# A change to a kernel

A Trainium2 kernel in raw Bass. Each change is traced through the code before it is run; then its result is given, and at the end why.

## The inputs

From the reference program:

~~~python
D_MODEL = 1024
BATCH = 1
SEQ = 256
DEPTH = 1
GLA_HEADS = 4
GLA_DK = 64
GLA_DV = 128
GLA_RANK = 16
GLA_TAU = 16.0
GLA_CHUNK = 64
MOBA_HEADS = 8
MOBA_HD = 64
MOBA_BLOCK = 256
MOBA_TOPK = 3
MOBA_QCHUNK = 64
ROPE_THETA = 10000.0
MIX_WIDTH = GLA_HEADS * GLA_DV + MOBA_HEADS * MOBA_HD
IN_SPLITS = (GLA_HEADS * GLA_DK, GLA_HEADS * GLA_DK, GLA_HEADS * GLA_DV, GLA_HEADS * GLA_DV,
             GLA_RANK, MOBA_HEADS * MOBA_HD, MOBA_HEADS * MOBA_HD, MOBA_HEADS * MOBA_HD)
IN_WIDTH = sum(IN_SPLITS)
PEER_HEADS = 8
PEER_NKEYS = 128
PEER_N = PEER_NKEYS * PEER_NKEYS
PEER_QDIM = 256
PEER_TOPK = 16
PEER_TOKCHUNK = 128
EPS = 1e-6
DEPTH_2 = 2
PLE_DIM = 256
BLOCK = 128
SB_HEADS = 8
SB_DIM = 64
SB_WIDTH = SB_HEADS * SB_DIM
HG_HEADS = 4
HG_DK = 128
HG_DV = 128
HG_QK = HG_HEADS * HG_DK
HG_V = HG_HEADS * HG_DV
HG_CHUNK = 64
AB_SPLITS = [SB_WIDTH] * 3 + [HG_QK] * 2 + [HG_V] * 2
AB_IN = sum(AB_SPLITS)
AB_OUT = SB_WIDTH + HG_V
SW_HEADS = 16
SW_KV_HEADS = 4
def setup_inputs(seed=0):
    out = dict(first_inputs(seed))
    for name, value in second_inputs(seed + 1).items():
        if name != "x":
            out[name + "_2"] = value
    return out
def setup_inputs(seed=0):
    import zlib
    import numpy as np
    out = dict(_drawn_inputs(seed))
    spreads = {}
    factors = {'gla_b_alpha': 2.838,
     'gla_out_norm_w': 4.944,
     'moba_q_norm_w': 8.0,
     'moba_k_norm_w': 8.0,
     'mix_scale': 5.554,
     'norm2_w': 25.589,
     'mix_norm_2': 3.925,
     'hg_out_norm_2': 7.07,
     'q_norm_2': 8.0,
     'k_norm_2': 8.0,
     'sinks_2': 64.0,
     'ffn_norm_2': 3.456,
     'ffn_conv_b_2': 3.612,
     'ple_norm_2': 64.0,
     'rel_bias_2': 4.992}
    for name, (base, spread) in spreads.items():
        noise = np.random.default_rng([zlib.crc32(name.encode()), seed]).standard_normal(out[name].shape)
        drawn = base * np.exp(spread * noise) if base else spread * noise
        out[name] = __import__('jax').numpy.asarray(drawn.astype(out[name].dtype))
    for name, factor in factors.items():
        out[name] = (out[name] * factor).astype(out[name].dtype)
    return out
~~~

## The kernel

This version passes the check below. Parts that the changes do not touch are left out, as marked.

~~~python
from contextlib import ExitStack
import numpy as np
import concourse.bass as bass
from concourse import mybir
F32 = mybir.dt.float32
F32R = mybir.dt.float32r
U32 = mybir.dt.uint32
ALU = mybir.AluOpType
ACT = mybir.ActivationFunctionType
AX = mybir.AxisListType.X
P = 128
D = 1024
S = 256
TT = S // P
KC = D // P
EPS = 1e-6
NEG = -1e30
GH, GDK, GDV, GRANK, CH = 4, 64, 128, 16, 64
HD = 64
PH, NKEYS, TOPK = 8, 128, 16
UNITS = TT * PH
SWH, SWKV, WIN, NBUCK = 16, 4, 128, 32
DFF = 2816
FT = DFF // P
LEVELS = [1, 2, 4, 8, 16, 32]
BANK = 512
PLAN = [("vecs", 1), ("norm0_0", 2), ("norm0_1", 2), ("win", 2), ("gr", 1), ("conv", 1), ("relb", 1),
# ... lines 28 to 36 left out
        ("hg_O", 2),
# ... lines 38 to 48 stand in the diff
_at = 0
for _name, _n in PLAN:
    J[_name], N[_name] = _at, _n
    _at += _n
END = {k: J[k] + N[k] for k in J}
def tile_job(name, n, t):
    if name == "win":
# ... lines 56 to 70 stand in the diff
    return J["score"] if m == 0 else J["score_rest"] + m - 1
def shape_constants():
# ... lines 73 to 75 left out
    cols, at = [], {}
# ... lines 77 to 87 left out
    half = HD // 2
# ... lines 89 to 115 left out
def build(nc, a, out, at):
    ctx = ExitStack()
    with ctx:
        sems = {}
        def sem(name):
            if name not in sems:
                sems[name] = ctx.enter_context(nc.semaphore(name))
            return sems[name]
        def sb(name, shape, dt=F32):
            return ctx.enter_context(nc.sbuf_tensor(name, shape, dt))
        SLOT, HALF = 4096, 2048
        O_RAW, O_HI, O_LO, O_SCR, O_XN, O_X, O_T, O_PROJ, O_A, O_B, O_END = np.cumsum(
# ... lines 128 to 130 left out
        def place(name, shape, col, dt=F32):
            return nc.alloc_sbuf_tensor_at(name, shape, dt, offset=base + 4 * col)
        RAW = place("weights_raw", [P, 2 * SLOT], O_RAW)
# ... lines 134 to 136 left out
        SCR = place("scratch", [P, 4096], O_SCR)
        XN = place("x_norm", [P, TT, D], O_XN)
        X = place("x_res", [P, TT, D], O_X)
        T = place("work_t", [P, KC * S], O_T)
        X_BOTH = place("x_normT", [P, O_B + 2048 + KC * S - O_T], O_T, F32R)
        XHI = X_BOTH[:, 0:KC * S].rearrange("p (c t) -> p c t", c=KC)
        UP_TOKENS = XN[:, 0, :]
        XN_PLE = place("x_norm_ple", [P, TT, D], O_SCR)
        XLO = X_BOTH[:, O_B + 2048 - O_T:].rearrange("p (c t) -> p c t", c=KC)
        PROJ = place("proj", [P, 7168], O_PROJ)
# ... lines 147 to 151 left out
        A = place("work_a", [P, 4096], O_A)
# ... lines 153 to 155 left out
        C = sb("consts", [P, sum(n for _, n in at.values())])
        VEC = sb("vec_cols", [P, 72])
        CONV = sb("conv_cols", [P, 2, 4 * 2 * FT])
        GAIN = sb("gain_rows", [P, 2 * GDV + 4 * HD])
# ... lines 160 to 166 stand in the diff
            return C[:, o:o + n]
# ... lines 168 to 173 left out
        def root_col(t):
            return SS[:, 2 + t:3 + t]
        PAIRS = (0, 1, 2, 3)
        MIX_PAIRS = {0: PAIRS, 1: PAIRS, 2: PAIRS}
        LB_GAIN, HG_GAIN = GAIN[:, 0:GDV], GAIN[:, GDV:2 * GDV]
        QK_GAIN = [GAIN[:, 2 * GDV + n * HD:2 * GDV + (n + 1) * HD] for n in range(4)]
        proj_in = PROJ[:, 0:6144].rearrange("p (t n) -> p t n", t=TT)
        proj_ab = PROJ[:, 0:7168].rearrange("p (t n) -> p t n", t=TT)
        proj_c = PROJ[:, 0:3072].rearrange("p (t n) -> p t n", t=TT)
        BIAS = PROJ[:, 3072:7168].rearrange("p (h s) -> p h s", h=SWH)
        KDUP = A[:, 3072:4096].rearrange("p (t h d n) -> p t h d n", t=TT, h=SWKV, d=2)
        KZT = B[:, 0:2048].rearrange("p (v t) -> p v t", v=8)
# ... lines 186 to 195 stand in the diff
        LEV = SCR[:, 3328:4096].rearrange("p (l t) -> p l t", l=6)
# ... lines 197 to 278 left out
        pe_done, evac_done = sem("pe_done"), sem("evac_done")
# ... lines 280 to 285 left out
        def cols512(m, c0, n=512):
# ... lines 287 to 293 left out
        C_ORDER = [2, 0, 1]
        RING = 4
        UP_BODIES = FT // RING
        def halves(n):
            return (2 * n, 2 * n + 1)
# ... lines 299 to 324 left out
        for name, n, h, src in PIECES:
# ... lines 326 to 360 left out
        def split_lo(eng, name, n):
            w = pieces[name, n]
            eng.wait_ge(raw_loaded[w.r], w.landed)
            eng.wait_ge(hi_ready[w.h], w.count)
            eng.tensor_tensor(w.lo[:, :], w.raw[:, :], w.hi[:, :].bitcast(F32), ALU.subtract).then_inc(lo_ready[w.h], 1)
        def window_stats(block, t):
            ss, rs, n = ((8, 56, 8), (104, 72, 8), (40, 48, 4))[block]
            return SS[:, ss + n * t:ss + n * (t + 1)], SS[:, rs + n * t:rs + n * (t + 1)]
        def ATT(u):
            return SS[:, 8 + 24 * (u % 2):32 + 24 * (u % 2)]
        block = ctx.enter_context(nc.Block())
# ... lines 372 to 487 left out
        def _(pool):
            def split(name, n):
                w = pieces[name, n]
                pool.wait_ge(raw_loaded[w.r], w.landed)
                pool.wait_ge(hi_ready[w.h], w.count)
                for c0 in range(0, HALF, BANK):
                    c = slice(c0, c0 + BANK)
                    ins = pool.tensor_tensor(w.lo[:, c], w.raw[:, c], w.hi[:, c].bitcast(F32), ALU.subtract)
                ins.then_inc(lo_ready[w.h], 1)
# ... lines 497 to 582 left out
            for l in range(2):
                for n in range(2, RING):
                    split(f"up{l}", n)
                def hidden(i, tiles):
                    for q in range(tiles):
# ... lines 588 to 593 left out
                        pool.wait_ge(sem("hidden_full"), i * RING + (FT * l + q + 1))
                        pool.wait_ge(sem("hidden_hi_ready"), i * RING + (FT * l + q + 1))
                        pool.tensor_tensor(lo, g, hi.bitcast(F32), ALU.subtract).then_inc(sem("hidden_ready"), 1)
# ... lines 597 to 600 left out
                    split(f"gate{l}", p)
# ... lines 602 to 615 stand in the diff
            def link(ins):
                own[0] += 1
# ... lines 618 to 627 stand in the diff
                    act.wait_ge(pe_done, j + n + 1)
                    if col is None:
                        ins = act.copy(XHI[:, 2 * m:2 * m + 2, :], PS[:, (j + n) % 8, :].rearrange("p (c t) -> p c t", c=2))
                    for c in range(0 if col is None else 2):
                        f = 2 * m + c
                        ins = nc.scalar.activation(XHI[:, f, :], PS[:, (j + n) % 8, c * S:(c + 1) * S], ACT.Copy,
                                                   scale=VEC[:, col + f:col + f + 1])
                    ins.then_inc(sem("x_hi_ready"), 1)
            def sqrt_table():
                nc.scalar.activation(SS[:, 94:95], eps_col, ACT.Sqrt)
# ... lines 638 to 658 left out
                act.wait_ge(sem("norm_rstd"), root_of)
# ... lines 660 to 674 left out
            def split(name, n):
                split_hi(act, act.copy, name, n)
# ... lines 677 to 705 left out
            act.wait_ge(evac_done, END["gla_cum"])
            nc.scalar.activation(gE, gB_, ACT.Exp).then_inc(sem("g_exp"), 1)
            nc.scalar.activation(gB_, gB_, ACT.Exp, scale=-1.0).then_inc(sem("g_exp"), 1)
            nc.scalar.activation(gS, gS, ACT.Exp).then_inc(sem("g_exp"), 1)
            act.wait_ge(evac_done, END["gla_dec"])
            nc.scalar.activation(DEC, gDECR, ACT.Exp).then_inc(sem("g_exp"), 1)
            moba_root(1)
            for p in halves(5):
                split("win", p)
# ... lines 715 to 721 stand in the diff
                act.wait_ge(sem("att_max"), u + 1)
                for h in range(8):
# ... lines 724 to 738 stand in the diff
            weights_out(J["mb_P0"], 0)
            exp_unit(1)
# ... lines 741 to 754 left out
            def residual_norm(k, name, between):
                sqrt_table()
                norm_root(k, 0, *(added(tile_job(name, n, 0)) for n in range(2)))
                norm_hi(k, 0)
                for piece in between:
                    split(*piece)
                norm_root(k, 1, *(added(tile_job(name, n, 1)) for n in range(2)))
                norm_hi(k, 1)
# ... lines 763 to 945 left out
                act.wait_ge(sem("norm_rstd"), roots[4 + 3 * l, t])
                nc.scalar.activation(GATE[:, t, n * BANK:(n + 1) * BANK], PS[:, j % 8, :], ACT.Sigmoid,
                                     scale=root_col(t)).then_inc(evac_done, 1)
            def act_ple(l, k):
# ... lines 950 to 969 left out
                if l == 0:
# ... lines 971 to 974 left out
                    norm_root(5, 1, (sem("ple_added"), 3), (sem("ple_added"), 4))
# ... lines 976 to 992 stand in the diff
                    act.wait_ge(evac_done, j + m)
                    for par in range(2):
                        d = KZT[:, 4 * m:4 * m + 4, :].rearrange("p (c h) t -> p c h t", h=2)[:, :, par, :]
# ... lines 996 to 1025 stand in the diff
        def _(v):
            own, counts = [0], {}
            def step(ins, s=None, wait=True):
                s = s or "dve_chain"
                counts[s] = counts.get(s, 0) + 1
                ins.then_inc(sem(s), 1)
                if wait:
                    v.wait_ge(sem(s), counts[s])
            def bank(j):
                v.wait_ge(pe_done, j + 1)
                return PS[:, j % 8, :]
            def freed(ins, j, wait=False):
                ins.then_inc(evac_done, 1)
                if wait:
                    v.wait_ge(evac_done, j + 1)
            def bc(ap, n, axis=2):
                x = ap.unsqueeze(axis)
                shape = list(x.shape)
                shape[axis] = n
                return x.broadcast_to(shape)
# ... lines 1046 to 1067 left out
            hi_no = [0]
            def x_lo(j, col=None, pairs=PAIRS):
                v.wait_ge(evac_done, j)
                for n, m in enumerate(pairs):
                    src = bank(j + n)
                    hi_no[0] += 1
                    v.wait_ge(sem("x_hi_ready"), hi_no[0])
# ... lines 1075 to 1077 left out
                    for c in range(0 if col is None else 2):
                        f = 2 * m + c
                        ins = nc.vector.scalar_tensor_tensor(out=XLO[:, f, :], in0=src[:, c * S:(c + 1) * S],
                                                             scalar=VEC[:, col + f:col + f + 1],
                                                             in1=XHI[:, f, :].bitcast(F32), op0=ALU.mult, op1=ALU.subtract)
# ... lines 1083 to 1091 stand in the diff
                for half in parts:
                    j = J[f"norm{k}_{t}"] + half
                    src = bank(j)
# ... lines 1095 to 1104 left out
            def evac_cols(name, n, dst, behind=None, order=None, between={}):
                for m in range(n):
# ... lines 1107 to 1115 left out
                    if behind and m in behind:
                        v.wait_ge(evac_done, j + 1)
                        behind[m]()
                v.wait_ge(evac_done, j + 1)
# ... lines 1120 to 1127 stand in the diff
                norm_lo(k, 0)
                if behind:
                    split_lo(v, *behind)
                residual(tile_job(name, 1, 1), 1, 1)
                norm_rstd(1)
                if last:
                    split_lo(v, *last)
            step(nc.vector.memset(SS[:, 95:96], EPS), "eps_ready")
            freed(nc.vector.tensor_copy(VEC[:, :], bank(J["vecs"])[:, 0:72]), J["vecs"], wait=True)
            for t in range(TT):
                norm_rstd(t)
            v.wait_ge(sem("norm_rstd"), rstd_no[0])
# ... lines 1140 to 1209 left out
            def head_norm(first_job, gates, dst, between=None):
                for t in range(TT):
                    freed(nc.vector.tensor_copy(OUTN[:, t], bank(first_job + t)), first_job + t, True)
                    step(nc.vector.tensor_tensor(SQ[:, t], OUTN[:, t], OUTN[:, t], ALU.mult), wait=(t == 1))
# ... lines 1214 to 1217 left out
                reciprocal_root(SS[:, 16:24], SS[:, 16:24])
                for t in range(TT):
# ... lines 1220 to 1226 stand in the diff
                st = ATT(u)
                v.wait_ge(evac_done, j)
                for m in range(8 // per):
                    src = bank(j + m).rearrange("p (h s) -> p h s", h=per)
                    d = PB[u % 2][:, m * BANK:(m + 1) * BANK].rearrange("p (h s) -> p h s", h=per)
                    freed(nc.vector.scalar_tensor_tensor(out=d, in0=src, scalar=HD ** -0.5, in1=add(m * per, per, cols),
# ... lines 1233 to 1245 stand in the diff
                v.wait_ge(sem("att_exp"), u + 1)
# ... lines 1247 to 1255 stand in the diff
                src = bank(jo).rearrange("p (h n) -> p h n", h=8)
                freed(nc.vector.tensor_tensor(dst.rearrange("p (h n) -> p h n", h=8), src, bc(den, HD), ALU.mult), jo, True)
# ... lines 1258 to 1467 left out
            v.wait_ge(sem("norm_rstd"), rstd_no[0])
# ... lines 1469 to 1569 left out
            head_norm(J["hg_O"], hg, XN[:, :, 512:1024], lambda: split_lo(v, "about", 1))
# ... lines 1571 to 1578 stand in the diff
                    for q in range(tiles):
                        if more is None or i or q >= 2:
                            v.wait_ge(sem("low_copied"), i * RING + ((FT - 2) * l + q - 1))
# ... lines 1582 to 1584 left out
                        if more is None:
                            w = pieces[f"up{l}", (q - 1) % RING]
                            v.wait_ge(hi_ready[w.h], i + (w.count + (1 if q else 0)))
                            nc.vector.tensor_tensor(w.lo[:, :], w.raw[:, :], w.hi[:, :].bitcast(F32),
                                                    ALU.subtract).then_inc(lo_ready[w.h], 1)
# ... lines 1590 to 1621 left out
            def vec_ple(l, k):
# ... lines 1623 to 1630 left out
                src = bank(j).rearrange("p (c t) -> p c t", c=2)
                step(nc.vector.tensor_copy(PHI[:, :, :], src))
                freed(nc.vector.tensor_tensor(PLO[:, :, :], src, PHI[:, :, :].bitcast(F32), ALU.subtract), j)
                split_lo(v, f"gate{l}", 3)
# ... lines 1635 to 1717 stand in the diff
            def bank(j):
                if j >= 8:
                    pe.wait_ge(evac_done, j - 7)
                return PS[:, j % 8, :]
            def spin(j, n, cols=S):
                b = bank(j)
                for _ in range(n):
                    pe.matmul(b[:, 0:cols], ident, C[:, 0:cols], start=True, stop=True)
            def transposes(j, blocks):
                b = bank(j)
                for n, src in enumerate(blocks):
                    ins = pe.transpose(b[:, n * P:(n + 1) * P], src, ident)
                ins.then_inc(pe_done, 1)
# ... lines 1731 to 1764 left out
            def split_weights(name, n, c):
# ... lines 1766 to 1772 stand in the diff
                    if half and between:
                        between()
# ... lines 1775 to 1801 stand in the diff
                    behind()
# ... lines 1803 to 1808 left out
            pe.transpose(PS[:, J["vecs"], 0:72], VROW[0:72, :], ident[0:72, 0:72]).then_inc(pe_done, 1)
# ... lines 1810 to 1869 left out
            def qk_T(j, sources):
                for m in range(len(sources) // 2):
                    transposes(j + m, [sources[2 * m + c](t) for c in range(2) for t in range(TT)])
            def columns(proj, c0, n):
                return [lambda t, c=c: proj[:, t, c0 + c * P:c0 + (c + 1) * P] for c in range(n)]
# ... lines 1875 to 1884 left out
            def attention_T(u, jp, t):
                pe.wait_ge(sem("att_exp"), u + 1)
                for m in range(2 * (t + 1)):
                    transposes(jp + m, [PB[u % 2][:, (4 * m + n) * P:(4 * m + n + 1) * P] for n in range(4)])
            def attended(jp, jo, t, values, weight=lambda b: PT[:, b, :]):
                nk = t + 1
                pe.wait_ge(evac_done, jp + 2 * nk)
                b = bank(jo)
                for h in range(8):
                    for k in range(nk):
                        ins = pe.matmul(b[:, h * HD:(h + 1) * HD], weight(h * nk + k), values(k, h),
                                        start=(k == 0), stop=(k == nk - 1))
                ins.then_inc(pe_done, 1)
# ... lines 1898 to 2123 left out
            def up_tokens(l, p, t):
                hi, lo = split_weights(f"up{l}", p, KC)
                b = bank(J[f"up{l}"] + 2 + 4 * t + p)
                pe.wait_ge(evac_done, END[f"norm{(3, 6)[l]}_{t}"])
                for c in range(KC):
                    ins = product(b[:, 0:S], xs(c, slice(t * P, (t + 1) * P)), (hi[:, c, :], lo[:, c, :]),
                                  c == 0, c == KC - 1)
                ins.then_inc(sem("up_tokens_done"), 1)
# ... lines 2132 to 2192 left out
            def ple(l, k):
# ... lines 2194 to 2198 left out
                def proj(t):
# ... lines 2200 to 2202 left out
                    for m in range(2):
                        cols = slice(m * BANK, (m + 1) * BANK)
# ... lines 2205 to 2212 left out
                    norm_T(5, 0)
# ... lines 2214 to 2266 stand in the diff
        'mix_scale', 'w_out', 'norm2_w', 'peer_w_query', 'peer_subkeys', 'peer_u', 'peer_v', 'p_2', 'mix_norm_2',
# ... lines 2268 to 2287 left out
~~~

## The check

Each version is built for the chip and then run in the instruction-level simulator with its race detector on. The run must end, and the outputs must be finite and agree with the reference within bounds. A version can fail by a data race, a semaphore race, a deadlock, NaN or inf, wrong values, a read of memory that it has not written, or a refusal by the build. The simulator fills memory that was never written with NaN and refuses most reads of bytes that still belong to an earlier tile.

## Change 1, to the kernel above

~~~diff
--- before.py
+++ after.py
@@ -38,11 +38,11 @@
         ("mix1", 4), ("about", 3), ("norm3_0", 2), ("about_last", 1), ("norm3_1", 2), ("up0", 2 * FT),
         ("down0_0", 2), ("norm4_0", 2), ("down0_1", 2), ("pT0", 1), ("gate0_first", 1), ("norm4_1", 2), ("gate0_mid", 1),
         ("proj0_0", 2), ("gate0", 2), ("norm5_0", 2), ("proj0_1", 2),
-        ("norm5_1", 2), ("c_first", 1), ("c", 3), ("sw_K", 2), ("c_2", 1), ("sw_Q0", 2), ("c_2b", 1),
-        ("sw_L0", 2), ("sw_L1", 4), ("sw_P0", 2), ("sw_O0", 1), ("sw_Q1", 2), ("sw_P1", 4), ("sw_L2", 2), ("sw_L3", 4),
-        ("sw_P2", 2), ("sw_O1", 1), ("sw_P3", 4), ("sw_O2", 1), ("mix2", 2), ("sw_O3", 1), ("mix2b", 2)]
-SW_UNITS = 4
-PLAN += [("cout", 3), ("norm6_0", 2), ("cout_last", 1), ("norm6_1", 2), ("up1", 2 * FT),
+        ("norm5_1", 2), ("c_first", 1), ("c_0b", 1), ("c_1", 1), ("sw_K", 2), ("c_2", 1), ("sw_Q00", 1), ("c_1b", 1), ("sw_Q10", 1),
+        ("sw_L0", 2), ("sw_L1", 2), ("sw_Q01", 1), ("c_2b", 1), ("sw_P0", 2), ("sw_L2", 4), ("sw_P1", 2), ("sw_Q11", 1), ("sw_O0", 2),
+        ("sw_L3", 4), ("sw_O1", 2), ("sw_P2", 4), ("mix2_0", 2), ("sw_O2", 2), ("cout_00", 1), ("sw_P3", 4), ("sw_O3", 2),
+        ("mix2_1", 2), ("cout_10", 1), ("cout_01", 1), ("norm6_0", 2), ("cout_11", 1), ("norm6_1", 2)]
+PLAN += [("up1", 2 * FT),
          ("down1_0", 2), ("norm7_0", 2), ("down1_1", 2), ("pT1", 1), ("gate1_first", 1), ("norm7_1", 2), ("gate1_mid", 1),
          ("proj1_0", 2), ("gate1", 2), ("proj1_1", 2)]
 J, N = {}, {}
@@ -56,15 +56,15 @@
         if n in (1, 5):
             return (J[f"win_{n}"], J[f"win_{n}b"])[t]
         return t + (J["win"] if n == 0 else J["win_2"] if n == 2 else J["win_3"] + 2 * (n - 3))
-    if name in ("wout", "about", "cout"):
+    if name == "cout":
+        return J[f"cout_{n}{t}"]
+    if name in ("wout", "about"):
         return J[name + "_last"] if n == t == 1 else J[name] + 2 * t + n
     if name == "ab":
         return J[f"ab_{n}b"] if t and f"ab_{n}b" in J else J[f"ab_{n}"] + t
     if name.startswith("gate"):
         return (J[name + "_first"], J[name + "_mid"], J[name], J[name] + 1)[2 * t + n]
-    if n == 2:
-        return J["c_2b"] if t else J["c_2"]
-    return J[name + "_first"] if n == t == 0 else J[name] + 2 * n + t - 1
+    return J[(("c_first", "c_0b"), ("c_1", "c_1b"), ("c_2", "c_2b"))[n][t]]
 def query_job(m):
     return J[f"query_{m}"] if m < 3 else J["query_rest"] + m - 3
 def score_job(m):
@@ -160,7 +160,7 @@
         ALB = sb("alpha_bias", [P, GH * GDK])
         SINK = sb("sink_rows", [P, SWH])
         NEG_SINK = sb("neg_sink_rows", [P, SWH])
-        SS = sb("stats", [P, 120])
+        SS = sb("stats", [P, 184])
         PS = ctx.enter_context(nc.psum_tensor("ps", [P, 8, BANK], F32))
         def const(name):
             o, n = at[name]
@@ -186,10 +186,15 @@
         QT = SCR[:, 2048:4096].rearrange("p (v t) -> p v t", v=8)
         PB = [A[:, 0:2048], SCR[:, 0:2048]]
         PT = A[:, 2048:4096].rearrange("p (b t) -> p b t", t=P)
-        def window_weights(u, b, n=1):
-            o = b % 8 * P
-            cols = proj_c[:, b // 8, o:o + n * P] if u % 2 else A[:, 2048 + o:2048 + o + n * P]
-            return cols.rearrange("p (b t) -> p b t", t=P)
+        WIN_V = proj_c[:, :, 1024:1024 + SWKV * (HD + 1)].rearrange("p t (h n) -> p t h n", n=HD + 1)
+        WIN_K = SCR[:, 1024:1536].rearrange("p (t h n) -> p t h n", t=TT, h=SWKV)
+        WIN_SQ = {(0, 0): SCR[:, 512:768], (0, 1): SCR[:, 768:1024], (1, 0): A[:, 0:512], (2, 0): A[:, 512:1024],
+                  (1, 1): A[:, 1024:1536], (2, 1): SCR[:, 0:512]}
+        WIN_PB = [A[:, 0:1024], A[:, 1024:2048], SCR[:, 0:2048], A[:, 2048:4096]]
+        WIN_PT = [x.rearrange("p (b t) -> p b t", t=P) for x in (proj_c[:, 0, 0:1024], XN[:, 1, :], A[:, 0:2048], SCR[:, 0:2048])]
+        K_GAIN = SCR[:, 1536:1536 + HD]
+        def win_stats(u):
+            return SS[:, 120 + 16 * u:128 + 16 * u], SS[:, 128 + 16 * u:136 + 16 * u]
         M0, M1, M2 = (ROWS[:, n * SLOT:(n + 1) * SLOT] for n in (1, 3, 5))
         ST = M1[:, 0:1536].rearrange("p (c h v) -> p c h v", c=3, h=4)
         KSC = M1[:, 1536:3072].rearrange("p (c n) -> p c n", c=3)
@@ -602,14 +607,10 @@
                 split(f"gate{l}", 2)
                 split(f"proj{l}", 0)
                 if l == 0:
-                    for p in range(0, 4, 2):
+                    for p in (0, 2, 5):
                         split("c", p)
-                    pool.wait_ge(sem("att_max"), TT + 1)
-                    split("cout", 0)
-                    pool.wait_ge(evac_done, END["sw_O0"])
-                    split("cout", 1)
-                    pool.wait_ge(sem("att_max"), TT + 3)
-                    split("cout", 2)
+                    for p in range(3):
+                        split("cout", p)
         @block.scalar
         def _(act):
             own = [0]
@@ -618,10 +619,10 @@
                 ins.then_inc(sem("act_chain"), 1)
                 act.wait_ge(sem("act_chain"), own[0])
             root_no, rstd = [0], sem("root_done")
-            def root(dst, src, n):
+            def root(dst, src, n, eps=None):
                 root_no[0] += 1
                 act.wait_ge(sem("sumsq_ready"), root_no[0])
-                nc.scalar.activation(dst, src, ACT.Sqrt, bias=eps_col, scale=1.0 / n).then_inc(rstd, 1)
+                nc.scalar.activation(dst, src, ACT.Sqrt, bias=eps_col if eps is None else eps, scale=1.0 / n).then_inc(rstd, 1)
             def x_hi(j, col=None, pairs=PAIRS, jobs=(0, 1, 2, 3)):
                 for n in jobs:
                     m = pairs[n]
@@ -715,7 +716,7 @@
             act.wait_ge(evac_done, tile_job("win", 4, 1) + 1)
             nc.scalar.activation(proj_in[:, :, 1024:1536], proj_in[:, :, 1024:1536], ACT.Silu).then_inc(sem("silu_gate"), 1)
             att_no = [0]
-            def exp_unit(t, sink=None):
+            def exp_unit(t):
                 u, cols = att_no[0], (t + 1) * P
                 att_no[0] += 1
                 neg_max = ATT(u)[:, 8:16]
@@ -724,15 +725,11 @@
                     w = PB[u % 2][:, h * cols:(h + 1) * cols]
                     ins = nc.scalar.activation(w, w, ACT.Exp, bias=neg_max[:, h:h + 1])
                 ins.then_inc(sem("att_exp"), 1)
-                if sink:
-                    act.wait_ge(sem("sink_ready"), u - TT + 1)
-                    nc.scalar.activation(ATT(u)[:, 0:8], ATT(u)[:, 0:8], ACT.Exp).then_inc(sem("sink_exp"), 1)
-            def weights_out(j, t, u=None):
+            def weights_out(j, t, dst=PT):
                 for m in range(2 * (t + 1)):
                     act.wait_ge(pe_done, j + m + 1)
                     act.wait_ge(evac_done, j + m)
-                    dst = PT[:, 4 * m:4 * m + 4, :] if u is None else window_weights(u, 4 * m, 4)
-                    act.copy(dst, PS[:, (j + m) % 8, :].rearrange("p (b t) -> p b t", b=4)).then_inc(evac_done, 1)
+                    act.copy(dst[:, 4 * m:4 * m + 4, :], PS[:, (j + m) % 8, :].rearrange("p (b t) -> p b t", b=4)).then_inc(evac_done, 1)
             for p in halves(0):
                 split("wout", p)
             exp_unit(0)
@@ -976,17 +973,21 @@
                     split("c", 3)
             act_ffn(0, 3, "about")
             act_ple(0, 4)
-            def window_roots(block):
-                for t in range(TT):
-                    root(*window_stats(block, t)[::-1], HD)
-            def window_root(block, t):
-                root(*window_stats(block, t)[::-1], HD)
-            def window_columns(j, n, dst):
-                for m in range(n):
-                    act.wait_ge(pe_done, j + m + 1)
-                    act.wait_ge(evac_done, j + m)
-                    act.copy(dst[:, 2 * m:2 * m + 2, :],
-                             PS[:, (j + m) % 8, :].rearrange("p (c t) -> p c t", c=2)).then_inc(evac_done, 1)
+            def exp_table():
+                nc.scalar.activation(SS[:, 94:95], eps_col, ACT.Exp)
+            def window_squares(m, t):
+                j = tile_job("c", m, t)
+                act.wait_ge(pe_done, j + 1)
+                sq = WIN_SQ[m, t]
+                nc.scalar.activation(sq, PS[:, j % 8, 0:sq.shape[1]], ACT.Square).then_inc(sem("window_squared"), 1)
+            def window_root(m, t):
+                root(*window_stats((2, 0, 1)[m], t)[::-1], HD, SS[:, 88 + t:89 + t])
+            def window_queries(block, t):
+                j = J[f"sw_Q{block}{t}"]
+                act.wait_ge(pe_done, j + 1)
+                act.wait_ge(evac_done, j)
+                act.copy(QT[:, 4 * block:4 * block + 4, t * P:(t + 1) * P],
+                         PS[:, j % 8, :].rearrange("p (c t) -> p c t", c=4)).then_inc(evac_done, 1)
             def window_key_pairs(j):
                 for m in range(2):
                     act.wait_ge(pe_done, j + m + 1)
@@ -996,30 +997,60 @@
                         ins = nc.scalar.activation(d, PS[:, (j + m) % 8, :].rearrange("p (c t) -> p c t", c=2), ACT.Copy,
                                                    scale=const("head_rows")[:, par:par + 1])
                     ins.then_inc(evac_done, 1)
-            for t in range(TT):
-                window_root(2, t)
-            for p in range(4, 6):
-                split("c", p)
-            for t in range(TT):
-                window_root(0, t)
+            def window_exp(u):
+                sink_exp, neg_max = win_stats(u)
+                cols = (u // 2 + 1) * P
+                act.wait_ge(sem("window_max"), u + 1)
+                for h in range(8):
+                    w = WIN_PB[u][:, h * cols:(h + 1) * cols]
+                    ins = nc.scalar.activation(w, w, ACT.Exp, bias=neg_max[:, h:h + 1])
+                ins.then_inc(sem("window_exp"), 1)
+                act.wait_ge(sem("sink_ready"), u + 1)
+                nc.scalar.activation(sink_exp, sink_exp, ACT.Exp).then_inc(sem("sink_exp"), 1)
+            def window_weights(u):
+                weights_out(J[f"sw_P{u}"], u // 2, WIN_PT[u])
+            def window_hi(t):
+                for half in range(2):
+                    j = J[f"mix2_{t}"] + half
+                    act.wait_ge(pe_done, j + 1)
+                    act.copy(XHI[:, 4 * half:4 * half + 4, t * P:(t + 1) * P],
+                             PS[:, j % 8, :].rearrange("p (c t) -> p c t", c=4)).then_inc(sem("x_hi_ready"), 1)
+            window_squares(0, 0)
+            window_root(0, 0)
+            window_squares(0, 1)
+            split("c", 4)
+            window_root(0, 1)
+            split("c", 5)
+            window_squares(1, 0)
+            window_root(1, 0)
             window_key_pairs(J["sw_K"])
-            window_columns(J["sw_Q0"], 2, QT[:, 0:4])
-            window_root(1, 0)
-            for p in halves(0):
-                split("cout", p)
+            window_squares(2, 0)
+            window_root(2, 0)
+            window_queries(0, 0)
+            window_squares(1, 1)
             window_root(1, 1)
-            exp_unit(0, sink=True)
-            weights_out(J["sw_P0"], 0, 0)
-            exp_unit(1, sink=True)
-            window_columns(J["sw_Q1"], 2, QT[:, 4:8])
-            weights_out(J["sw_P1"], 1, 1)
+            window_queries(1, 0)
+            exp_table()
+            split("cout", 0)
+            window_exp(0)
+            window_queries(0, 1)
+            window_exp(1)
+            sqrt_table()
+            window_squares(2, 1)
+            window_root(2, 1)
+            exp_table()
+            window_weights(0)
+            split("cout", 1)
+            window_weights(1)
+            window_queries(1, 1)
+            window_exp(2)
             split("cout", 2)
-            for u in range(2, SW_UNITS):
-                exp_unit(u % 2, sink=True)
-                weights_out(J[f"sw_P{u}"], u % 2, u)
-            x_hi(J["mix2"], jobs=(0, 1))
+            window_weights(2)
+            window_hi(0)
+            window_exp(3)
             split("cout", 3)
-            x_hi(J["mix2b"] - 2, jobs=(2, 3))
+            window_weights(3)
+            window_hi(1)
             act_ffn(1, 6, "cout")
             act_ple(1, 7)
         @block.vector
@@ -1083,9 +1114,12 @@
                     freed(ins, j + n)
                 v.wait_ge(evac_done, j + len(pairs))
             rstd_no, norm_hi_no = [0], [0]
-            def norm_rstd(t):
+            def norm_rstd(t, eps=None):
                 rstd_no[0] += 1
                 v.wait_ge(sem("norm_root"), rstd_no[0])
+                if eps is not None:
+                    step(nc.vector.scalar_tensor_tensor(out=eps, in0=SS[:, 2 + t:3 + t], scalar=EPS, in1=SS[:, 2 + t:3 + t],
+                                                        op0=ALU.mult, op1=ALU.mult))
                 nc.vector.reciprocal(SS[:, 2 + t:3 + t], SS[:, 2 + t:3 + t]).then_inc(sem("norm_rstd"), 1)
             def norm_lo(k, t, parts=(0, 1)):
                 v.wait_ge(evac_done, J[f"norm{k}_{t}"])
@@ -1120,8 +1154,8 @@
             def residual(j, t, m):
                 d = X[:, t, m * BANK:(m + 1) * BANK]
                 freed(nc.vector.tensor_tensor(d, bank(j), d, ALU.add), j)
-            def residual_norm(k, name, behind=None, last=None):
-                for n in range(2):
+            def residual_norm(k, name, behind=None, last=None, first=0):
+                for n in range(first, 2):
                     residual(tile_job(name, n, 0), 0, n)
                 norm_rstd(0)
                 residual(tile_job(name, 0, 1), 1, 0)
@@ -1220,7 +1254,7 @@
                     o4, d4 = (x[:, t].rearrange("p (h n) -> p h n", n=GDV) for x in (OUTN, dst))
                     step(nc.vector.tensor_tensor(d4, o4, bc(SS[:, 16 + 4 * t:20 + 4 * t], GDV), ALU.mult), "mixed", t == 1)
             att_no = [0]
-            def logits(j, t, add, sink=None):
+            def logits(j, t, add):
                 u, cols = att_no[0], (t + 1) * P
                 att_no[0] += 1
                 per = BANK // cols
@@ -1233,13 +1267,8 @@
                                                          op0=ALU.mult, op1=ALU.add), j + m, m == 8 // per - 1)
                 view = PB[u % 2][:, 0:8 * cols].rearrange("p (h s) -> p h s", h=8)
                 step(nc.vector.tensor_reduce(st[:, 8:16], view, AX, ALU.max))
-                if sink is None:
-                    step(nc.vector.tensor_scalar(st[:, 8:16], st[:, 8:16], -1.0, None, ALU.mult), "att_max")
-                else:
-                    step(nc.vector.scalar_tensor_tensor(out=st[:, 8:16], in0=st[:, 8:16], scalar=-1.0, in1=NEG_SINK[:, sink],
-                                                        op0=ALU.mult, op1=ALU.min), "att_max")
-                    step(nc.vector.tensor_tensor(st[:, 0:8], SINK[:, sink], st[:, 8:16], ALU.add), "sink_ready")
-            def attended(u, jo, t, dst, sinks=None):
+                step(nc.vector.tensor_scalar(st[:, 8:16], st[:, 8:16], -1.0, None, ALU.mult), "att_max")
+            def attended(u, jo, t, dst):
                 nk = t + 1
                 st = ATT(u)
                 den = st[:, 16:24]
@@ -1247,9 +1276,6 @@
                 view = PB[u % 2][:, 0:8 * nk * P].rearrange("p (h s) -> p h s", h=8)
                 if jo is None:
                     step(nc.vector.tensor_reduce(den, view, AX, ALU.add))
-                    if sinks is not None:
-                        v.wait_ge(sem("sink_exp"), sinks)
-                        step(nc.vector.tensor_tensor(den, den, st[:, 0:8], ALU.add))
                     step(nc.vector.reciprocal(den, den))
                     return
                 v.wait_ge(evac_done, jo)
@@ -1571,8 +1597,8 @@
             x_lo(J["mix1"])
             for p in halves(1):
                 split_lo(v, "about", p)
-            def vec_ffn(l, k, name):
-                residual_norm(k, name, (f"up{l}", 0), (f"up{l}", 1))
+            def vec_ffn(l, k, name, first=0):
+                residual_norm(k, name, (f"up{l}", 0), (f"up{l}", 1), first)
                 norm_lo(k, 1)
                 j0 = J[f"up{l}"]
                 def conv(i, tiles, more):
@@ -1635,83 +1661,110 @@
                 norm_lo(k, 1)
                 ple_add(l, 0)
                 if l == 0:
-                    norm_rstd(0)
+                    norm_rstd(0, SS[:, 88:89])
                     split_lo(v, "c", 1)
                     norm_lo(5, 0)
                 ple_add(l, 1)
                 if l == 0:
                     norm_lo(5, 1)
-                    norm_rstd(1)
+                    norm_rstd(1, SS[:, 89:90])
                     v.wait_ge(sem("norm_rstd"), rstd_no[0])
             vec_ffn(0, 3, "about")
             vec_ple(0, 4)
-            def window_norm(block, t, ready=None, between=None):
-                n = SWKV if block == 2 else 8
-                x = proj_c[:, t, 512 * block:512 * block + n * HD].rearrange("p (h n) -> p h n", n=HD)
-                sq = A[:, 0:n * HD].rearrange("p (h n) -> p h n", n=HD)
-                ss, rs = window_stats(block, t)
-                step(nc.vector.tensor_tensor(sq, x, x, ALU.mult))
+            squared = [0]
+            def window_norm(m, t, between=None):
+                n = 8 if m else SWKV
+                j = tile_job("c", m, t)
+                sq = WIN_SQ[m, t].rearrange("p (h n) -> p h n", n=HD)
+                ss, rs = window_stats((2, 0, 1)[m], t)
+                squared[0] += 1
+                v.wait_ge(sem("window_squared"), squared[0])
                 step(nc.vector.tensor_reduce(ss, sq, AX, ALU.add), "sumsq_ready")
                 if between:
                     between()
                 reciprocal_root(rs, rs)
-                step(nc.vector.tensor_tensor(x, x, bc(rs, HD), ALU.mult))
-                step(nc.vector.tensor_tensor(x, x, bc(QK_GAIN[3 if block == 2 else 2], n, 1), ALU.mult), ready)
-                return x
-            def window_columns(m, t):
-                j = tile_job("c", m, t)
-                c = C_ORDER[m]
-                freed(nc.vector.tensor_scalar(proj_c[:, t, c * BANK:(c + 1) * BANK], bank(j), root_col(t), None, ALU.mult), j, wait=True)
-            def window_keys(t):
-                keys = window_norm(2, t)
-                step(nc.vector.tensor_copy(KDUP[:, t], bc(keys, 2)), "keys_ready")
+                v.wait_ge(evac_done, j)
+                src = bank(j)[:, 0:n * HD].rearrange("p (h n) -> p h n", n=HD)
+                dst = proj_c[:, t, 512 * m - 512:512 * m].rearrange("p (h n) -> p h n", n=HD) if m else WIN_K[:, t]
+                freed(nc.vector.tensor_tensor(dst, src, bc(rs, HD), ALU.mult), j, True)
+            def window_keys(t, between=None):
+                src = bank(tile_job("c", 0, t))[:, 256:512].rearrange("p (h n) -> p h n", n=HD)
+                step(nc.vector.tensor_scalar(WIN_V[:, t, :, 0:HD], src, root_col(t), None, ALU.mult), wait=False)
+                window_norm(0, t, between)
+                for d in range(2):
+                    ins = nc.vector.tensor_tensor(KDUP[:, t, :, d, :], WIN_K[:, t], bc(K_GAIN, SWKV, 1), ALU.mult)
+                step(ins, "keys_ready")
+            def window_logits(u):
+                t, g = u // 2, u % 2
+                cols, per = (t + 1) * P, BANK // ((t + 1) * P)
+                j = J[f"sw_L{u}"]
+                v.wait_ge(evac_done, j)
+                for m in range(8 // per):
+                    src = bank(j + m).rearrange("p (h s) -> p h s", h=per)
+                    d = WIN_PB[u][:, m * BANK:(m + 1) * BANK].rearrange("p (h s) -> p h s", h=per)
+                    bias = BIAS[:, 8 * g + m * per:8 * g + (m + 1) * per, 2 * P - cols:2 * P]
+                    freed(nc.vector.scalar_tensor_tensor(out=d, in0=src, scalar=HD ** -0.5, in1=bias, op0=ALU.mult, op1=ALU.add),
+                          j + m, m == 8 // per - 1)
+            def window_max(u):
+                t, g = u // 2, u % 2
+                sink_exp, neg_max = win_stats(u)
+                sinks = slice(8 * g, 8 * g + 8)
+                view = WIN_PB[u].rearrange("p (h s) -> p h s", h=8)
+                step(nc.vector.tensor_reduce(neg_max, view, AX, ALU.max))
+                step(nc.vector.scalar_tensor_tensor(out=neg_max, in0=neg_max, scalar=-1.0, in1=NEG_SINK[:, sinks],
+                                                    op0=ALU.mult, op1=ALU.min), "window_max")
+                step(nc.vector.tensor_tensor(sink_exp, SINK[:, sinks], neg_max, ALU.add), "sink_ready")
+            def window_out(u):
+                t, g = u // 2, u % 2
+                sink_exp, den = win_stats(u)
+                j = J[f"sw_O{u}"]
+                v.wait_ge(sem("sink_exp"), u + 1)
+                v.wait_ge(evac_done, j)
+                banks = [bank(j + m)[:, 0:4 * (HD + 1)].rearrange("p (h n) -> p h n", n=HD + 1) for m in range(2)]
+                for m in range(2):
+                    step(nc.vector.tensor_tensor(den[:, 4 * m:4 * m + 4], banks[m][:, :, HD], sink_exp[:, 4 * m:4 * m + 4], ALU.add),
+                         wait=m == 1)
+                step(nc.vector.reciprocal(den, den))
+                for m in range(2):
+                    o = XN[:, t, g * 512 + m * 256:g * 512 + (m + 1) * 256].rearrange("p (h n) -> p h n", n=HD)
+                    freed(nc.vector.tensor_tensor(o, banks[m][:, :, 0:HD], bc(den[:, 4 * m:4 * m + 4], HD), ALU.mult), j + m, m == 1)
+            def window_lo(t):
+                v.wait_ge(evac_done, J[f"mix2_{t}"])
+                for half in range(2):
+                    j = J[f"mix2_{t}"] + half
+                    hi_no[0] += 1
+                    v.wait_ge(sem("x_hi_ready"), hi_no[0])
+                    x = slice(4 * half, 4 * half + 4), slice(t * P, (t + 1) * P)
+                    freed(nc.vector.tensor_tensor(XLO[:, x[0], x[1]], bank(j).rearrange("p (c t) -> p c t", c=4),
+                                                  XHI[:, x[0], x[1]].bitcast(F32), ALU.subtract), j)
             v.wait_ge(sem("gain_loaded"), 16 * 8)
-            step(nc.vector.tensor_scalar(NEG_SINK[:, :], SINK[:, :], -1.0, None, ALU.mult))
-            window_columns(0, 0)
-            split_lo(v, "c", 3)
-            window_keys(0)
-            window_columns(0, 1)
+            step(nc.vector.tensor_scalar(NEG_SINK[:, :], SINK[:, :], -1.0, None, ALU.mult), wait=False)
+            step(nc.vector.tensor_tensor(K_GAIN, QK_GAIN[2], QK_GAIN[3], ALU.mult))
+            step(nc.vector.memset(WIN_V[:, :, :, HD:HD + 1], 1.0), wait=False)
+            window_keys(0, lambda: split_lo(v, "c", 3))
             window_keys(1)
-            for p in halves(2):
-                split_lo(v, "c", p)
-            for t in range(TT):
-                window_columns(1, t)
-                window_norm(0, t, "queries_ready")
-            v.wait_ge(evac_done, J["c_2"])
-            window_columns(2, 0)
-            window_norm(1, 0, "queries_ready")
-            v.wait_ge(evac_done, J["c_2b"])
-            window_columns(2, 1)
+            split_lo(v, "c", 4)
+            window_norm(1, 0)
+            window_norm(2, 0)
+            window_norm(1, 1)
             v.wait_ge(sem("bias_loaded"), 16)
-            first = att_no[0]
-            def window_logits(u):
-                t, g = u % 2, u // 2
-                def biased(h0, n, cols):
-                    return BIAS[:, 8 * g + h0:8 * g + h0 + n, 2 * P - cols:2 * P]
-                logits(J[f"sw_L{u}"], t, biased, sink=slice(8 * g, 8 * g + 8))
-            def window_sums(u):
-                attended(first + u, None, u % 2, None, sinks=u + 1)
-            def window_out(u):
-                t, g = u % 2, u // 2
-                attended(first + u, J[f"sw_O{u}"], t, XN[:, t, g * 512:(g + 1) * 512])
-            def first_logits():
-                for u in range(2):
-                    window_logits(u)
-            window_norm(1, 1, "queries_ready", first_logits)
-            window_sums(0)
+            for u in range(2):
+                window_logits(u)
+                window_max(u)
+            window_norm(2, 1)
+            window_logits(2)
+            window_max(2)
             window_out(0)
-            window_sums(1)
-            window_logits(2)
             window_logits(3)
             window_out(1)
-            window_sums(2)
-            window_sums(3)
+            window_max(3)
+            window_lo(0)
             window_out(2)
-            x_lo(J["mix2"], pairs=(0, 1))
+            split_lo(v, "cout", 3)
+            residual(tile_job("cout", 0, 0), 0, 0)
             window_out(3)
-            split_lo(v, "cout", 3)
-            x_lo(J["mix2b"], pairs=(2, 3))
-            vec_ffn(1, 6, "cout")
+            window_lo(1)
+            vec_ffn(1, 6, "cout", 1)
             vec_ple(1, 7)
         @block.tensor
         def _(pe):
@@ -1766,7 +1819,7 @@
                 w = pieces[name, n]
                 pe.wait_ge(lo_ready[w.h], w.count)
                 return part(w.hi, c), part(w.lo, c)
-            def dense_tile(name, n, t, x_ready=(None, None), between=None, parts=(0, 1)):
+            def dense_tile(name, n, t, x_ready=(None, None), between=None, parts=(0, 1), chunks=(0, 1, 2, 3)):
                 j = tile_job(name, n, t)
                 b = bank(j) if 0 in parts else PS[:, j % 8, :]
                 for half in parts:
@@ -1775,27 +1828,21 @@
                     if x_ready[half] is not None:
                         pe.wait_ge(evac_done, x_ready[half])
                     hi, lo = split_weights(name, 2 * n + half, 4)
-                    for c in range(4):
+                    for c in chunks:
                         f = 4 * half + c
                         ins = product(b, xs(f, slice(t * P, (t + 1) * P)), (hi[:, c, :], lo[:, c, :]), f == 0, f == KC - 1)
-                if 1 in parts:
+                if 1 in parts and 3 in chunks:
                     ins.then_inc(pe_done, 1)
             def normed(k, t):
                 return J[f"norm{k}_{t}"] + 1, J[f"norm{k}_{t}"] + 2
             def dense_chunk(name, n):
                 for t in range(TT):
                     dense_tile(name, n, t)
-            def residual_dense(name, k, ready, behind=None, between=None, behind_norm=None, idle=0):
-                if between:
-                    dense_tile(name, 0, 0, ready, parts=(0,))
-                    between()
-                    dense_tile(name, 1, 0, parts=(0,))
-                    dense_tile(name, 0, 0, ready, parts=(1,))
-                    dense_tile(name, 1, 0, parts=(1,))
-                else:
+            def residual_dense(name, k, ready, behind=None, behind_norm=None, idle=0, first=True):
+                if first:
                     dense_tile(name, 0, 0, ready)
                     dense_tile(name, 1, 0)
-                dense_tile(name, 0, 1)
+                dense_tile(name, 0, 1, (None, None) if first else ready)
                 norm_T(k, 0)
                 dense_tile(name, 1, 1)
                 if behind:
@@ -2214,53 +2261,65 @@
                 proj(1)
             ffn(0, 3, 4)
             ple(0, 4)
+            def window_keys():
+                pe.wait_ge(sem("keys_ready"), TT)
+                for m in range(2):
+                    transposes(J["sw_K"] + m, [KDUP[:, t, 2 * m + c].rearrange("p d n -> p (d n)") for c in range(2) for t in range(TT)])
+            def window_queries(block, t):
+                pe.wait_ge(evac_done, tile_job("c", block + 1, t) + 1)
+                transposes(J[f"sw_Q{block}{t}"], [proj_c[:, t, 512 * block + c * P:512 * block + (c + 1) * P] for c in range(4)])
+            def window_logits(u):
+                t, g = u // 2, u % 2
+                pe.wait_ge(evac_done, END[f"sw_Q{g}{t}"])
+                logits(J[f"sw_L{u}"], t, lambda h: (8 * g + h) // 2, lambda h: ((8 * g + h) // 4) * 2 + h % 2)
+            def window_T(u):
+                pe.wait_ge(sem("window_exp"), u + 1)
+                for m in range(2 * (u // 2 + 1)):
+                    transposes(J[f"sw_P{u}"] + m, [WIN_PB[u][:, (4 * m + n) * P:(4 * m + n + 1) * P] for n in range(4)])
+            def window_out(u):
+                t, g = u // 2, u % 2
+                pe.wait_ge(evac_done, END[f"sw_P{u}"])
+                for m in range(2):
+                    b = bank(J[f"sw_O{u}"] + m)
+                    for n in range(4):
+                        h = 4 * m + n
+                        for k in range(t + 1):
+                            ins = pe.matmul(b[:, n * (HD + 1):(n + 1) * (HD + 1)], WIN_PT[u][:, h * (t + 1) + k, :],
+                                            WIN_V[:, k, (8 * g + h) // 4, :], start=(k == 0), stop=(k == t))
+                    ins.then_inc(pe_done, 1)
+            def window_mixed(t):
+                pe.wait_ge(evac_done, END[f"sw_O{2 * t + 1}"])
+                for half in range(2):
+                    transposes(J[f"mix2_{t}"] + half, [XN[:, t, (4 * half + c) * P:(4 * half + c + 1) * P] for c in range(4)])
+            def mix_ready(t):
+                return J[f"mix2_{t}"] + 1, J[f"mix2_{t}"] + 2
             dense_tile("c", 0, 0, normed(5, 0), lambda: norm_T(5, 1))
             dense_tile("c", 0, 1, normed(5, 1))
-            dense_chunk("c", 1)
-            pe.wait_ge(sem("keys_ready"), TT)
-            for m in range(2):
-                transposes(J["sw_K"] + m, [KDUP[:, t, 2 * m + c].rearrange("p d n -> p (d n)") for c in range(2) for t in range(TT)])
-            dense_tile("c", 2, 0)
-            def window_queries(block):
-                pe.wait_ge(sem("queries_ready"), TT * (block + 1))
-                qk_T(J[f"sw_Q{block}"], columns(proj_c, 512 * block, 4))
-            def window_logits(u):
-                t, g = u % 2, u // 2
-                pe.wait_ge(evac_done, END[f"sw_Q{g}"])
-                logits(J[f"sw_L{u}"], t, lambda h: (8 * g + h) // 2, lambda h: ((8 * g + h) // 4) * 2 + h % 2)
-            def window_T(u):
-                attention_T(TT + u, J[f"sw_P{u}"], u % 2)
-            def window_out(u):
-                g = u // 2
-                attended(J[f"sw_P{u}"], J[f"sw_O{u}"], u % 2,
-                         lambda k, h: proj_c[:, k, 1280 + ((8 * g + h) // 4) * HD:1280 + ((8 * g + h) // 4 + 1) * HD],
-                         lambda b: window_weights(u, b)[:, 0, :])
-            def window_mixed(g, j):
-                pe.wait_ge(evac_done, END[f"sw_O{2 * g + 1}"])
-                qk_T(j, columns_of_tiles(4 * g))
-            def columns_of_tiles(c0):
-                return [lambda t, c=c: XN[:, t, c * P:(c + 1) * P] for c in range(c0, c0 + 4)]
-            dense_tile("c", 2, 1, between=lambda: window_queries(0))
+            dense_tile("c", 1, 0)
+            dense_tile("c", 2, 0, between=window_keys)
+            dense_tile("c", 1, 1, between=lambda: window_queries(0, 0))
+            window_queries(1, 0)
             window_logits(0)
             window_logits(1)
-            spin(J["sw_P0"], 3)
+            dense_tile("c", 2, 1, between=lambda: window_queries(0, 1))
             window_T(0)
-            spin(J["sw_O0"], 2)
+            window_logits(2)
+            window_T(1)
+            window_queries(1, 1)
             window_out(0)
-            window_queries(1)
-            window_T(1)
-            window_logits(2)
             window_logits(3)
-            spin(J["sw_P2"], 3)
+            window_out(1)
             window_T(2)
-            window_out(1)
-            spin(J["sw_P3"], 2)
+            window_mixed(0)
+            window_out(2)
+            dense_tile("cout", 0, 0, mix_ready(0))
             window_T(3)
-            window_out(2)
-            window_mixed(0, J["mix2"])
+            dense_tile("cout", 1, 0, parts=(0,))
             window_out(3)
-            residual_dense("cout", 6, (END["mix2"], END["mix2b"]), lambda: up_tokens(1, 0, 0),
-                           lambda: window_mixed(1, J["mix2b"]), lambda: up_tokens(1, 1, 0))
+            dense_tile("cout", 1, 0, parts=(1,), chunks=(0, 1))
+            window_mixed(1)
+            dense_tile("cout", 1, 0, parts=(1,), chunks=(2, 3))
+            residual_dense("cout", 6, mix_ready(1), lambda: up_tokens(1, 0, 0), lambda: up_tokens(1, 1, 0), first=False)
             ffn(1, 6, 7)
             ple(1, 7)
 _INS = ['x', 'norm1_w', 'w_in', 'gla_w_alpha', 'gla_b_alpha', 'gla_out_norm_w', 'moba_q_norm_w', 'moba_k_norm_w',
~~~

### Trace

1. The diff, hunk by hunk.
- `PLAN`: renumbers the jobs from `c_first` to `norm6_1`; a job's PSUM bank is its number modulo 8.
- `tile_job`: new names for `c` and `cout`.
- `SS`: 120 to 184 columns.
- Views: `WIN_V` in `proj_c`; `WIN_K`, `K_GAIN` in SCR; `WIN_SQ`, `WIN_PB`, `WIN_PT` over A, SCR, XN, `proj_c`.
- Pool: splits c 0, 2, 5 and cout 0 to 2; the `att_max` and `sw_O0` waits go.
- ACT: `root` takes an eps; squares from PSUM; new exp, weights and hi helpers.
- Vector: eps from `norm_rstd`; norms from PSUM; a ones column replaces the sums; `residual_norm` gains `first`.
- PE: `dense_tile` gains `chunks`; `residual_dense` loses `between`; new window sequence.

2. Job numbers, counted from `c_first` = 0: c_0b 1, c_1 2, K 3-4, c_2 5, Q00 6, c_1b 7, Q10 8, L0 9-10, L1 11-12, Q01 13, c_2b 14, P0 15-16, L2 17-20, P1 21-22, Q11 23, O0 24-25, L3 26-29, O1 30-31, P2 32-35, mix2_0 36-37, O2 38-39, cout_00 40, P3 41-44, O3 45-46, mix2_1 47-48, cout_10 49, cout_01 50, norm6_0 51-52, cout_11 53. Does PE finish jobs in this order? K sits inside c_2, Q00 inside c_1b, Q01 inside c_2b. The pieces of cout_10 increment only with `if 1 in parts and 3 in chunks`, after `window_mixed(1)`. The order matches throughout.

3. cout_10 stays open across O3 and mix2_1. Its bank is that of job 41. `pe.wait_ge(evac_done, j - 7)` gives 42, so the first P3 bank has been copied. Jobs 45 to 48 use other banks, so their `start=True` does not touch its bits. This closes.

4. Is `evac_done` incremented in job order? `window_norm` has `v.wait_ge(evac_done, j)` before its `freed`; the ACT copies wait j or j + m; the logits and outputs wait j. `residual(tile_job("cout", 0, 0), 0, 0)` has no own wait, but `window_out(2)` ended by waiting for 40. Job 49's residual follows 47 and 48 on the same Vector queue. All increments are ordered.

5. Cycle through DVE, ACT and PE? First trip: ACT squares (0,0), DVE reduces, ACT roots, DVE scales. The squares and roots run (0,0), (0,1), (1,0), (2,0), (1,1), (2,1) on both engines, so counts 1 to 6 of `window_squared` and the next six of `sumsq_ready` pair up. `window_key_pairs` waits evac 3, given after root (1,0), which ACT has already issued.
Middle: `window_exp(1)` needs DVE max 1, which precedes DVE norm (2,1), which needs ACT's later square. DVE L2 waits 17, given by ACT weights 0. ACT weights 1 waits 21, given by L2. Q11 waits 23; DVE out 0 waits 24, after Q11. ACT exp 2 needs max 2, issued before out 0.
Last: ACT weights 2 waits 32 from DVE out 1; hi 0 precedes exp 3; DVE max 3 precedes lo 0. DVE `split_lo(v, "cout", 3)` waits for ACT's split, which follows exp 3, and max 3 is done. DVE residual 40 releases weights 3; out 3, hi 1, lo 1 follow. No cycle.

6. Weight pieces: c 2, 3 now live until c_1b and c 4, 5 until c_2b, together. Does cout 0 overwrite one? The slot map and release lines are left out. In printed order ACT reaches `split("cout", 0)` after `window_queries(1, 0)` saw job 8 done, so job 7 is done; cout 1 to 3 come after job 15, so job 14 is done. Pool follows `hi_ready`. c 4 follows c_0b. Low halves: Pool 0, 2, 5, DVE 1, 3, 4: each once.

7. Overlapping views. `WIN_PB[0]`, `[1]` cover the squares in A; `window_logits(0)` follows the reductions of (1,0), (2,0), (1,1), each waited. `WIN_PB[2]` covers SCR 0:2048 with `WIN_K`, `K_GAIN` and square (2,1); all were consumed by DVE in waited steps. `WIN_PB[3]` covers KDUP, which PE read at jobs 3-4; L3 is job 26.
`WIN_PT[0]` covers the t = 0 queries, read at jobs 6 and 8, written after 15. `WIN_PT[1]` is `XN[:, 1, :]`; `window_out(2)` overwrites it only after `pe_done` of job 38, past O1; the Trainium skill states that matmuls complete in program order. `WIN_PT[2]` covers PB 0 and 1, transposed at 15 to 22, written after 32. `WIN_PT[3]` covers PB 2, transposed at 32-35, written after 41.

8. `K_GAIN` lies in SCR 1536:1600, inside `XN_PLE` t = 1. DVE writes it without waiting for any c job. Could PE still be reading that row? `norm_lo(5, 1)` reads `bank(j)` of both norm5_1 halves, so those transposes are complete, and `norm_rstd(1)` waited for `norm_root`. The ones memset in `proj_c` comes later still, after PE's earlier jobs. Other aliases of PROJ are left out.

9. Values. `norm_rstd` stores EPS times root squared before the reciprocal, with a waited step. Normalising unscaled q' by sqrt(mean q'^2 + EPS·root^2) equals the old norm of q'/root. Key and query gains multiply inside the dot product, so `K_GAIN` is their product. V still takes `root_col`. `WIN_V` fills 0:64 from V and 64 with 1.0, so column `HD` is the exp sum; `sink_exp` is added as before. Blocks `h * (t + 1) + k` match the transposed order. u = 2t + g holds on all engines. `win_stats(3)` ends at 184. `den` reuses `neg_max` only after `sink_exp`, which follows ACT's reads of it.

10. Operand legality: the norm product and `window_out` read one PSUM tensor plus one SBUF tensor. O banks hold 260 columns. `Square` reads at most 512. Per-head `start=True` clears bits, but earlier heads in that bank are finished.

11. PSUM concurrency: is ACT's `Square` on `PS[:, j % 8, 0:sq.shape[1]]` ordered against DVE's V read, `bank(tile_job("c", 0, t))[:, 256:512]`? Both wait only for `pe_done` of c_first. For t = 0 nothing orders the two reads, and the columns are disjoint parts of one bank. The Trainium skill's PSUM page warns that on the chip even two readers in one bank × quadrant collide. Neither access writes PSUM, so the bytes depend on no order; whether the simulator's detector counts read against read is not shown. This stays an open exposure. For c 1 and c 2, DVE reads only after the root, which follows the square.

12. The removed `between` parameter and names such as `J["c"]` or `SW_UNITS` might be used in left-out lines; nothing printed does so. Waits on `mix2_t`: `mix_ready(1)` guards cout_01, and mix_ready(0), awaited by cout_00, guards all of cout_10.

13. Weighing: order, cycles, aliases and arithmetic close. The riskiest write, `WIN_PT[1]` into XN row 1, is closed by `pe_done` of O2 before `window_out(2)`. The one exposure is the read-read bank overlap in step 11, possible as a bank conflict but with no writer involved. The forecast is a pass, with that conflict as the leading alternative.

Verdict before the run: it passes the check (chance of passing: 66 in 100).

### Result

The version failed with a data race.

~~~text
PsumBankConflict: PSUM bank conflict (core 0): DVE READ(ps) and the earlier Activation READ(ps) both use PSUM bank 2, partitions 0-31, and nothing orders them: the earlier instruction is Activation instruction #1031 and engine DVE is only synchronized with Activation instructions through #1029.
Prior Instruction I-2607 : ACT Activation wait:S[pe_done]>=235 out=[dt.float32@scratch_53_set+512:[[4096, 128], [1, 256]]] in=[dt.float32@ps_set+1024:[[4096, 128], [1, 256]], 0, 1, 0] func=ActivationFunctionType.Square  update:S[window_squared]++1
Current Instruction I-5148 : DVE TensorScalarPtr wait:S[pe_done]>=235 out=[dt.float32@proj_59_set+1024:[[7168, 128], [65, 4], [1, 64]]] in=[dt.float32@ps_set+1280:[[4096, 128], [1, 256]], dt.float32@stats_set+2:[[184, 128], [1, 1]]] op0=AluOpType.mult reverse0=False op1=AluOpType.bypass reverse1=False apply_transpose=False is_tensor_scalar_addr=False is_scalar_tensor_tensor=False is_tensor_tensor_scan=False negate_second_output=False  update:S[dve_chain]++1
~~~

## Trying a fix

Step 11 found this: Activation #1031, I-2607, is the `Square` of `c_first`; DVE I-5148 is the `WIN_V` read. Both wait only for `pe_done` 235 (job 234, bank 2). The read must wait for that square's `window_squared`, for t = 1 also.

~~~diff
--- before.py
+++ after.py
@@ -1690,4 +1690,5 @@
             def window_keys(t, between=None):
                 src = bank(tile_job("c", 0, t))[:, 256:512].rearrange("p (h n) -> p h n", n=HD)
+                v.wait_ge(sem("window_squared"), squared[0] + 1)
                 step(nc.vector.tensor_scalar(WIN_V[:, t, :, 0:HD], src, root_col(t), None, ALU.mult), wait=False)
                 window_norm(0, t, between)
~~~

`squared[0] + 1` is 1 for t = 0 and 2 for t = 1, the counts `window_norm` awaits next. The square for t = 1 needs only root (0, 0), whose sum DVE has already given, so no cycle arises. Both reads still precede `freed`. Other printed ACT and DVE reads of one bank are ordered by `window_squared` or `x_hi_ready`. The remaining risk is a second fault among aliases in left-out lines, hidden by the early stop. Chance of passing: 77 in 100.

The patched version failed with a data race.

~~~text
RaceCondition: Single-core race (core 0)
WRITE(stats) without proper synchronization with prior op WRITE(stats) which is Activation instruction #1049, but this WRITE is only synchronized with Activation instructions through #1048.
Prior Instruction I-2646 : ACT Activation out=[dt.float32@stats_set+94:[[184, 128], [1, 1]]] in=[dt.float32@stats_set+95:[[184, 128], [1, 1]], 0, 1, 0] func=ActivationFunctionType.Exp 
Current Instruction I-2675 : ACT Activation out=[dt.float32@stats_set+94:[[184, 128], [1, 1]]] in=[dt.float32@stats_set+95:[[184, 128], [1, 1]], 0, 1, 0] func=ActivationFunctionType.Sqrt 
~~~

### A second try, on top of the first

The PSUM conflict no longer shows; another fault that the early stop hid now does. I-2646, Activation #1049, is the `Exp` that the first `exp_table()` writes to `SS[:, 94:95]`; I-2675 is the `Sqrt` of the next `sqrt_table()`, into the same column. #1049 bears no increment. Between the two, ACT waits in `split("cout", 0)`, `window_exp(0)`, `window_queries(0, 1)` and `window_exp(1)`, for work that reaches back only to #1048, the copy of `window_queries(1, 0)`. Queue order alone does not order the writes. The change added `exp_table` and this early switch back. The dummy write needs a completion wait, and `link` supplies one without another column. The second `exp_table()` needs no other cure: root (2, 1) waits for a sum of a square issued after that `Sqrt`.

~~~diff
--- before.py
+++ after.py
@@ -975,5 +975,5 @@
             act_ple(0, 4)
             def exp_table():
-                nc.scalar.activation(SS[:, 94:95], eps_col, ACT.Exp)
+                link(nc.scalar.activation(SS[:, 94:95], eps_col, ACT.Exp))
             def window_squares(m, t):
                 j = tile_job("c", m, t)
~~~

`link` increments `act_chain` and makes ACT wait for that count, so every later write of column 94 follows the `Exp`. The wait depends only on ACT itself, so it adds no cycle. The count stays right if left-out lines raise `act_chain` only through `link`, which is likely. The printed in-place exps and copies of the window sequence over shared views are ordered through DVE or PE. A later alias fault, or a value error, remains the main risk. Chance of passing: 77 in 100.

The patched version passed the check.

The run confirms that both races are gone and that outputs agree (not run on a chip). Both patches cure by ordering. The first adds only the missing wait. `link` also makes ACT wait at the second `exp_table()`. The try finds that `Exp` ordered after the `Sqrt` before it, and the next `Sqrt` is ordered too: the second copy of `window_weights(0)` waits for the first, which ACT issues after that `Exp`. So this wait is more than the fault needs, and no run tested the patch without it. The `act_chain` count rested, as the try said, on left-out lines.

## Why change 1 failed

The rule for the first fault is in the message and on the Trainium skill's PSUM page: two engines may not access one bank × quadrant together, reads and disjoint columns included. Before the change DVE alone read each `c` bank, in `window_columns`, and squared the copy in SBUF.

For the second fault, the check wants two ACT writes to the same bytes ordered by a completion wait or an explicit drain, even within ACT's own queue. Before the change this stretch had no dummy `Exp` and no early `sqrt_table()`. No printed line reads column 94, so this race breaks the check's rule, but nothing printed shows that it could change an output.

For the first fault, a chip would be harmed whenever the two reads overlap: the PSUM page gives status 1004 and mostly wrong data for colliding readers. This kernel on a chip: not run.

The trace in hindsight. Step 11 found the exact pair and cited the rule. It then weakened it with "Neither access writes PSUM, so the bytes depend on no order", which contradicts the page it cites: colliding readers mostly return wrong data. It also left open whether the detector counts two readers; the first result shows that it does. The order is missing on every schedule, since one `pe_done` value releases both sides.

Step 11 spoke of t = 0 alone. The same call for t = 1 was unordered too: it read `c_0b` before DVE waited for the second `window_squared`. The wait in the patched version covers both. Step 11's claim for c 1 and c 2 is right: there DVE reads the bank only in the last product, after the square.

Step 13's "The one exposure" is false. Step 1 noted new exp helpers, but step 7 checked the views and left out the dummy column `SS[:, 94:95]`, which `exp_table` and `sqrt_table` share. That second race showed only once the first was gone. The job numbers of step 2 and the release count of step 3 recount correctly.

To carry over. When a change lets ACT and VectorE both read a matmul result straight from PSUM, look for a semaphore between the two reads of each bank × quadrant; a shared wait on the producer does not order them, and disjoint columns do not help. A write by either engine counts like a read. Look at ACT's dummy writes too: the check wants a wait or an explicit drain between two of them to one column, though both are on one engine. That wait must cover the first write's completion, and it may do so through a later instruction of the same engine or through another engine.
